# A change to a kernel

A Trainium2 kernel in raw Bass. Each change is traced through the code before it is run; then its result is given, and at the end why.

## The inputs

From the reference program:

~~~python
D_MODEL = 1024
BATCH = 1
SEQ = 256
DEPTH = 2
MIX_WIDTH = D_MODEL
MLA_HEADS = 8
MLA_V = (MIX_WIDTH // 2) // MLA_HEADS
MLA_NOPE = 64
MLA_ROPE = 32
MLA_Q_LORA = D_MODEL // 4
MLA_KV_LORA = D_MODEL // 8
FOX_HEADS = 8
FOX_HEAD_DIM = (MIX_WIDTH // 2) // FOX_HEADS
FOX_W = FOX_HEADS * FOX_HEAD_DIM
IN_SPLITS = (MLA_Q_LORA, MLA_KV_LORA, MLA_ROPE, FOX_W, FOX_W, FOX_W, FOX_HEADS)
IN_COLS = sum(IN_SPLITS)
Q_BLOCK = 128
ROPE_THETA = 10000.0
D_FF = D_MODEL * 7 // 2
N_EXPERTS = 8
TOP_K = 2
EPS = 1e-6
DEPTH_2 = 1
HEAD_DIM = 64
RWKV_HEADS = 8
RWKV_DIM = RWKV_HEADS * HEAD_DIM
LORA_W = 64
LORA_A = 64
LORA_G = 128
RWKV_COLS = 3 * RWKV_DIM + LORA_W + LORA_A + LORA_G
ATTN_PATTERNS = ((128, 1), (512, 4), (2048, 16))
ATTN_HEADS_PER_GROUP = 4
ATTN_HEADS = ATTN_HEADS_PER_GROUP * len(ATTN_PATTERNS)
ATTN_DIM = ATTN_HEADS * HEAD_DIM
ATTN_COLS = 3 * ATTN_DIM
ATTN_OUT_DIM = ATTN_HEADS_PER_GROUP * HEAD_DIM
ROT_DIM = HEAD_DIM // 4
ROPE_THETA_2 = 500000.0
def setup_inputs(seed=0):
    out = dict(first_inputs(seed))
    for name, value in second_inputs(seed + 1).items():
        if name != "x":
            out[name + "_2"] = value
    return out
def setup_inputs(seed=0):
    import zlib
    import numpy as np
    out = dict(_drawn_inputs(seed))
    spreads = {}
    factors = {'q_norm_g': 3.171,
     'norm1_g_2': 2.999,
     'a_gate0_2': 2.722,
     'gn_w_2': 25.458,
     'gn_b_2': 22.396,
     'q_norm_g_2': 6.99,
     'k_norm_g_2': 8.0,
     'b_merge_2': 6.474,
     'b_router_group_2': 33.715,
     'b_router_expert_2': 38.968,
     'norm2_g_2': 7.449}
    for name, (base, spread) in spreads.items():
        noise = np.random.default_rng([zlib.crc32(name.encode()), seed]).standard_normal(out[name].shape)
        drawn = base * np.exp(spread * noise) if base else spread * noise
        out[name] = jnp.asarray(drawn.astype(out[name].dtype))
    for name, factor in factors.items():
        out[name] = (out[name] * factor).astype(out[name].dtype)
    return out
~~~

## The kernel

This version passes the check below. Parts that the changes do not touch are left out, as marked.

~~~python
import itertools
from contextlib import ExitStack, nullcontext
import numpy as np
import concourse.bass as bass
from concourse import mybir
ALU = mybir.AluOpType
ACT = mybir.ActivationFunctionType
F32 = mybir.dt.float32
I32 = mybir.dt.int32
AX = mybir.AxisListType.X
P = 128
D = 1024
DT = D // P
T = 256
TT = T // P
SLOT = 2048
RING, LATE, EXTRA = 14, 2, 4
HEADS = 8
HD = 64
# ... lines 20 to 23 left out
def vector_columns():
    cols = []
# ... lines 26 to 31 left out
    at, out = 0, {}
    for name, n in cols:
        out[name] = slice(at, at + n)
# ... lines 35 to 41 stand in the diff
        out[name] = slice(at, at + n)
        at += n
    return out, at
STRICT, INCL, UNIT, RESET = slice(768, 832), slice(832, 896), slice(896, 960), slice(960, 1216)
# ... lines 46 to 54 left out
TAB, NTAB = table_columns()
# ... lines 56 to 58 left out
    def up(self, k=1):
        self.count += k
        return self.sem, k
    def at(self, n):
        return self.sem, n + self.base
    def last(self):
        return self.sem, self.base + self.count
# ... lines 66 to 90 left out
    def load(self, sp, j, turn=0):
        p = self.order[j % self.slots]
        at = turn * self.n + (self.first + j)
# ... lines 94 to 104 left out
    def ready(self, pe, j, turn=0):
# ... lines 106 to 109 left out
    def done(self, j, turn=0):
        return self.ring.used, turn * self.n + (self.first + j + 1)
class Pieces:
    def __init__(self, room, starts, arrived, used, source, widths, follows=None, turned=0):
        self.room, self.starts, self.arrived, self.used, self.source = room, starts, arrived, used, source
        self.widths, self.n, self.follows, self.turned = widths, len(widths), follows, turned
# ... lines 116 to 119 left out
        at = self.starts[j % len(self.starts)]
        return self.room[:, at:at + self.widths[j]]
    def freed(self, j):
# ... lines 123 to 125 left out
        line = self.ends[j] - self.room.shape[1]
# ... lines 127 to 129 left out
    def load(self, sp, j, turn=0):
# ... lines 131 to 140 left out
    def ready(self, eng, j, turn=0):
        at = (self.turned + turn) * (16 * self.per) + 16 * (j // len(self.arrived) + 1)
        eng.wait_ge(self.arrived[j % len(self.arrived)], at)
        return self.place(j)
    def done(self, j, turn=0):
        return self.used, (self.turned + turn) * self.n + (j + 1)
SHARED = {"turned_ready": "flip_out",
# ... lines 148 to 151 left out
          "g_done": "z_done", "g_out": "z_out", "keys_ready": "kk_step", "key_squares": "state_out",
          "key_sums": "state_done", "key_roots": "inv_out", "prepared": "forget_step", "bonus_ready": "row_out",
          "bonus_sums": "mask_done", "bonus_out": "mask_out", "rot_out": "turn_out", "outer_ready": "act_step",
# ... lines 155 to 161 stand in the diff
        self.counters, self.family = {}, ""
        self.ctx = ctx
        sb = self.persistent
# ... lines 165 to 167 left out
        self.xT = sb("x_chan", [P, DT, T])
        self.hT = sb("h_chan", [P, DT, T])
# ... lines 170 to 174 left out
        self.bank = [ctx.enter_context(nc.psum_tensor(f"bank{i}", [P, 512], F32)) for i in range(8)]
# ... lines 176 to 180 left out
    def open_late(self, ctx):
        room = ctx.enter_context(self.nc.sbuf_tensor("late", [P, (LATE + EXTRA) * SLOT + 6 * T], F32))
# ... lines 183 to 197 left out
    def counter(self, name):
        name = self.family + SHARED.get(name, name)
        if name not in self.counters:
            self.counters[name] = Counter(self.ctx.enter_context(self.nc.semaphore(name)))
        return self.counters[name]
# ... lines 203 to 210 left out
    def t(self, name):
        return self.tab[:, TAB[name]]
def spread(ap, n):
    return ap.unsqueeze(1).broadcast_to([ap.shape[0], n, ap.shape[1]])
# ... lines 215 to 217 left out
    def link(ins):
        ins.then_inc(*sig.up())
        eng.wait_ge(*sig.last())
    return link
def keep_warm(k, bank, n):
    ident = k.t("ident")
    for _ in range(n):
        k.nc.tensor.matmul(bank[:, 0:P], ident, ident, start=True, stop=True)
def dve_modulation(k, dve, loads, slots, l, c_row, product, link, first=0):
# ... lines 227 to 237 left out
ADA_FIRST, ADA_LATE = 8, 12
# ... lines 239 to 247 left out
    small = k.counter("small_arrived")
    act_step = k.counter("act_step")
    x_arrived = k.counter("x_arrived")
    c_row, product = (k.hT[:, i:i + 4, :].rearrange("p t n -> p (t n)") for i in (0, 4))
# ... lines 252 to 293 left out
    def __init__(self, k, square, groups, bank, lead="ones", count=None):
        self.k, self.square, self.groups, self.bank = k, square, groups, bank
# ... lines 296 to 298 left out
        at = 0
        for src, n, _ in self.groups:
# ... lines 301 to 303 left out
        k, at = self.k, 0
# ... lines 305 to 307 left out
                mm = k.nc.tensor.matmul(self.bank[g][:, 0:T], k.t("ones"),
                                        self.square[:, at + t, :], start=(t == 0), stop=(t == n - 1))
# ... lines 310 to 313 left out
        for g, (_, _, width) in enumerate(self.groups):
# ... lines 315 to 326 left out
        self.k, self.bank = k, bank
# ... lines 328 to 330 left out
    def act_square(self, act, i, src, scale=1.0):
# ... lines 332 to 337 left out
        self.k.nc.tensor.matmul(bank[:, 0:T], self.k.t("ones"), self.k.rstd[:, 1 + i % 3, :], start=first, stop=last)\
# ... lines 339 to 351 left out
        ones, rstd = self.k.t("ones"), self.k.rstd
# ... lines 353 to 357 left out
    def act_root(self, act, width=D):
# ... lines 359 to 372 left out
class TokenNorm(StreamNorm):
    def pe_sums(self, pe):
        rstd, last = self.k.rstd, 1 + (DT - 1) % 2
# ... lines 376 to 388 left out
    def pe_router(self, pe, weights, bank, tiles, ready):
        R = weights.shape[2]
# ... lines 391 to 397 left out
def stage_mixer(k, l, loads, nxt, norm, nxt_norm, side=None):
    nc = k.nc
    S = k.counter
    dve_step, act_step = S("dve_step"), S("act_step")
    tile_done, tile_out = S("tile_done"), S("tile_out")
    with ExitStack() as ctx:
        def sb(name, shape, dt=F32):
            return ctx.enter_context(nc.sbuf_tensor(f"{name}{l}", shape, dt))
        qm, km = sb("qm", [P, HEADS, T]), sb("km", [P, HEADS, T])
        qf, kf = sb("qf", [P, HEADS, T]), sb("kf", [P, HEADS, T])
        vm, vf = sb("vm", [P, TT, 512]), sb("vf", [P, TT, 512])
        cos, sin = sb("cos", [P, T]), sb("sin", [P, T])
# ... lines 410 to 412 left out
        cq, ckv, misc = latent[:, 0:2, :], latent[:, 2:3, :], latent[:, 3, :]
        sums = sb("sums", [P, 2, 3 * HEADS])
        oT = k.hT
        sq = score[:, 0, 0:3 * T].rearrange("p (t n) -> p t n", t=3)
# ... lines 417 to 423 stand in the diff
        items += [("value", UKV, t) for t in range(TT)] + [("tile", j, m) for j in range(6, 10) for m in range(2)]
        ends = [n + 1 == len(items) or items[n + 1][1] != items[n][1] for n in range(len(items))]
        def item_done(n):
# ... lines 427 to 433 stand in the diff
            def _(sp):
                sp.dma_start(k.posi[:, :], k.dram["pos1"].partition_broadcast(P)).then_inc(*S("small_arrived").up(16))
                if side is not None:
                    sp.dma_start(ada_c, k.dram["c_row"].partition_broadcast(P)).then_inc(*S("ada_arrived").up(16))
# ... lines 438 to 461 left out
            def _(pe):
                def product(n):
# ... lines 464 to 468 left out
                    if kind == "tile":
                        w = slot_tiles(w)
                        for t in range(DT):
# ... lines 472 to 476 left out
                            else:
                                mm = nc.tensor.matmul(b[:, 0:T], k.hT[:, t, i * P:(i + 1) * P], w[:, t, :],
                                                      start=(t == 0), stop=(t == DT - 1))
# ... lines 480 to 487 stand in the diff
                    else:
# ... lines 489 to 491 left out
                def latent_sums():
                    for g, tiles in enumerate(((0, 1), (2,))):
                        pe.wait_ge(*lat_squares.at(tiles[-1] + 1))
                        for t in tiles:
# ... lines 496 to 508 stand in the diff
                        pe.wait_ge(*lat_ready.at(2))
                    if n == 16:
                        pe.wait_ge(*lat_ready.at(3))
# ... lines 512 to 519 stand in the diff
                if l:
                    norm.act_root(act)
                norm.act_shift(act, k.hT, k.mod[:, l, 0:8])
                if side is not None:
                    act.wait_ge(*S("ada_arrived").at(16))
                    a(ada_c, ada_c, ACT.Silu).then_inc(*act_step.up())
                for n, (kind, j, i) in enumerate(items):
# ... lines 527 to 533 stand in the diff
                        a(vm[:, i, :], b[:, :], ACT.Copy).then_inc(*tile_out.up())
                    elif j < 2:
                        if n < 3:
                            a(sq[:, n, :], b[:, 0:T], ACT.Square).then_inc(*lat_squares.up())
                        a((cq[:, 0, :], cq[:, 1, :], ckv[:, 0, :], misc[:, :])[n], b[:, 0:T], ACT.Copy)\
                            .then_inc(*tile_out.up())
                    elif j < 8:
                        dst, h0, scale = (qf, 2, HD ** -0.5) if j < 4 else (kf, 6, 1.0)
# ... lines 542 to 560 left out
            def _(dve):
# ... lines 562 to 593 left out
                v.tensor_tensor_scan(F, k.t("ones")[0:8, 0:1].broadcast_to([8, T]), lo, 0.0, ALU.mult,
                                     ALU.add).then_inc(*forget_step.up())
                dve.wait_ge(*forget_step.at(3))
                v.tensor_scalar(negF, F, -1.0, None, ALU.mult).then_inc(*forget_step.up())
                modulation(4, 5)
# ... lines 599 to 619 stand in the diff
                    dve_bias(k, l, slice(2 * ADA_FIRST, 2 * (ADA_FIRST + ADA_LATE)), link)
# ... lines 621 to 640 left out
                        pe.wait_ge(*S("tile_out").at(n - 3))
# ... lines 642 to 647 left out
                            mm = nc.tensor.matmul(group_sums[:, t // 4, :], k.t("ones"), sq[:, t, :], start=(t == 0),
                                                  stop=(t % 4 == 3), skip_group_check=True)
# ... lines 650 to 671 left out
                    v.tensor_tensor(part, out_banks[n % 4], inverse, ALU.mult).then_inc(*S("tile_out").up())
                    dve.wait_ge(*S("tile_out").last())
# ... lines 674 to 694 left out
    S = k.counter
# ... lines 696 to 698 left out
    prob_ready, turn_done, turn_out = S("prob_ready"), S("turn_done"), S("turn_out")
# ... lines 700 to 702 left out
    turned = [pT[:, i, :, :].rearrange("p (b h) n -> p b h n", b=2) for i in range(2)]
# ... lines 704 to 720 left out
            def turn(u):
                _, qb, _ = units[u]
                pe.wait_ge(*prob_ready.at(u + 1))
                if u >= 1:
                    pe.wait_ge(*turn_out.at(u))
                for kb in range(qb + 1):
                    for i in range(4):
                        mm = nc.tensor.transpose(k.bank[4 + kb][:, i * P:(i + 1) * P],
                                                 probs[u % 2][:, i, kb * P:(kb + 1) * P], k.t("ident"))
                mm.then_inc(*turn_done.up())
# ... lines 731 to 831 left out
def stage_dense(k, l, loads, nxt, norm, nxt_norm):
    nc = k.nc
    S = k.counter
    pairs = chunk_order(FFN_CHUNKS)
    where = {key: j for j, key in enumerate(pairs)}
    silu_done, hidden_ready, hidden_used = S("silu_done"), S("hidden_ready"), S("hidden_used")
    with ExitStack() as ctx:
        def sb(name, shape):
            return ctx.enter_context(nc.sbuf_tensor(name, shape, F32))
        silu = sb("dense_silu", [P, 2, 2, T])
        hidden = sb("dense_hidden", [P, 2, 2, T])
        c_row, product = sb("ada_c", [P, D]), sb("ada_product", [P, D])
        zeros = sb("zeros", [P, D])
# ... lines 845 to 847 left out
        own = 24 - ADA_FIRST - ADA_LATE
        side = Loads(side_ring, own + 24, 3)
        with nc.Block() as block:
            @block.sync
            def _(sp):
                sp.dma_start(c_row[:, :], k.dram["c_row"].partition_broadcast(P))\
                    .then_inc(*S("small_arrived").up(16))
                side.head(sp)
                sp.wait_ge(*S("pool_step").at(1))
                for i in range(MOE_ROWS // P):
                    sp.dma_start(k.dram["rows"][i * P:(i + 1) * P, :], zeros[:, :]).then_inc(*S("zeroed").up(16))
                for j in range(loads.slots, loads.n):
                    loads.load(sp, j)
                    done = j - loads.slots + 1
# ... lines 862 to 866 left out
            def _(pool):
                nc.gpsimd.memset(zeros[:, :], 0.0).then_inc(*S("pool_step").up())
# ... lines 869 to 950 left out
def stage_route(k, m, norm_gain, shift, norm, loads=None):
    nc = k.nc
    S = k.counter
    E, W, R = m.experts, m.width, m.router_cols
    dve_step, pe_step, act_step = S("dve_step"), S("pe_step"), S("act_step")
    small = m.small
# ... lines 957 to 1005 left out
            nc.tensor.matmul(k.bank[4][:, 0:E], k.t("tri"), m.chosen[:, 0, :], start=True, stop=True)
            nc.tensor.matmul(k.bank[4][:, E:2 * E], k.t("ones"), m.chosen[:, 0, :], start=True, stop=False)
            nc.tensor.matmul(k.bank[4][:, E:2 * E], k.t("tri"), m.chosen[:, 1, :], start=False, stop=True)
            nc.tensor.matmul(k.bank[4][:, 2 * E:3 * E], k.t("ones"), m.chosen[:, 0, :], start=True, stop=False)
            nc.tensor.matmul(k.bank[4][:, 2 * E:3 * E], k.t("ones"), m.chosen[:, 1, :], start=False, stop=True)\
# ... lines 1011 to 1030 left out
                link(v.tensor_reduce(col("at"), idx, AX, ALU.min))
                link(v.tensor_tensor(hot, iota[:, :, 0:n], col("at").broadcast_to([P, TT, n]), ALU.is_equal))
# ... lines 1033 to 1056 left out
                v.tensor_scalar(col("at"), col("m1"), 0.0, None, ALU.mult).then_inc(*S("logit_step").up())
# ... lines 1058 to 1068 left out
    v, small = k.nc.vector, m.small
    iota, idx, at = spread(k.t("iota")[:, 0:n], TT), small["idx"][:, :, 0:n], small["at"][:, :, :]
# ... lines 1071 to 1080 left out
        S = k.counter
# ... lines 1082 to 1087 left out
        self.rows = k.rstd[0:m.router_cols, 1, :]
# ... lines 1089 to 1118 left out
        nc.tensor.matmul(k.bank[4][:, 0:2 * E], k.t("tri"), m.chosen[:, :, :].rearrange("p t e -> p (t e)"), start=True,
                         stop=False, skip_group_check=True)
        nc.tensor.matmul(k.bank[4][:, E:2 * E], k.t("ones"), m.chosen[:, 0, :], start=False, stop=True,
                         skip_group_check=True).then_inc(*self.counts_done.up())
        for tok in range(TT):
            mm = nc.tensor.matmul(k.bank[0][:, 0:E], k.t("ones"), m.chosen[:, tok, :], start=(tok == 0),
                                  stop=(tok == TT - 1))
# ... lines 1126 to 1129 left out
        E, R, G, bias = m.experts, m.router_cols, 4, self.k.router_b
# ... lines 1131 to 1155 left out
        v.tensor_scalar(col["at"], col["m1"], 0.0, None, ALU.mult).then_inc(*self.logit_step.up())
# ... lines 1157 to 1169 left out
    small = m.small
    w, w1, hot1, hot2 = small["w"][:, :, :], small["w1"][:, :, :], small["hot1"][:, :, :], small["hot2"][:, :, :]
# ... lines 1172 to 1180 left out
def pick_slots(k, m, experts, link):
    W, n = m.width, experts.stop - experts.start
    for t in range(TT):
        own = m.pick[:, t, experts.start * W:experts.stop * W].rearrange("p (e w) -> p e w", e=n)
        last = k.nc.vector.tensor_tensor(own, spread(k.t("iota")[:, 1:W + 1], n), spread_last(m.place[:, t, experts], W),
                                         ALU.is_equal)
        if t < TT - 1 or experts.start:
            link(last)
        else:
            last.then_inc(*k.counter("picks_ready").up())
def pick_rest(k, m, first, link):
    pick_slots(k, m, slice(first, m.experts), link)
    k.nc.vector.memset(m.pick[:, :, m.experts * m.width:m.experts * m.width + P], 0.0)\
        .then_inc(*k.counter("picks_ready").up())
def gate_slots(k, m, dve):
    batches = m.experts * m.width // m.block // 4
    for t in range(TT):
        if t > 0 and m.gated[t] is m.gated[0]:
            dve.wait_ge(*k.counter("turn_done").at(t * batches))
        k.nc.vector.tensor_tensor(m.gated[t].rearrange("p (e w) -> p e w", e=m.experts),
                                  m.pick[:, t, 0:m.experts * m.width].rearrange("p (e w) -> p e w", e=m.experts),
                                  spread_last(m.gates[:, t, :], m.width), ALU.mult)\
            .then_inc(*k.counter("mask_ready").up())
def gate_turns(k, m, pe, t, banks):
    B, batches = m.block, m.experts * m.width // m.block // 4
    pe.wait_ge(*k.counter("mask_ready").at(t + 1))
    for b in range(batches):
        n = t * batches + b
        if n >= len(banks):
            pe.wait_ge(*k.counter("turn_out").at(n - len(banks) + 1))
        for i in range(4):
            mm = k.nc.tensor.transpose(banks[n % len(banks)][0:B, i * P:(i + 1) * P],
                                       m.gated[t][:, (4 * b + i) * B:(4 * b + i + 1) * B], k.t("ident"))
        mm.then_inc(*k.counter("turn_done").up())
def gate_out(k, m, act, t, banks):
    B, batches = m.block, m.experts * m.width // m.block // 4
    for b in range(batches):
        n = t * batches + b
        act.wait_ge(*k.counter("turn_done").at(n + 1))
        k.nc.scalar.activation(m.gate_t[0:B, 4 * b:4 * b + 4, t * P:(t + 1) * P],
                               banks[n % len(banks)][0:B, :].rearrange("p (g n) -> p g n", g=4), ACT.Copy)\
            .then_inc(*k.counter("turn_out").up())
# ... lines 1223 to 1225 left out
TILE = 32
QUADS = P // TILE
QUAD_SLOTS = 32
MOE_ROWS = 8 * 96
WIDE, NARROW = 512, 384
# ... lines 1231 to 1242 left out
class BlockWork:
    def __init__(self, k, m, loads, looped):
        S = k.counter
        self.k, self.m, self.loads, self.looped = k, m, loads, looped
        self.picked, self.xg_ready = S("picked"), S("xg_ready")
        self.silu_done, self.hidden_ready = S("silu_done"), S("hidden_ready")
        self.turned_ready = S("turned_ready")
        self.rows_arrived = None if looped else S("rows_arrived")
        self.y_ready, self.spread_done, self.acc_done = S("y_ready"), S("spread_done"), S("acc_done")
        bank = k.bank
        self.gate_bank, self.up_bank = bank[0:3], bank[3:6]
# ... lines 1254 to 1269 left out
    def pe_spread(self, pe, g):
        m, W = self.m, self.m.width
        pe.wait_ge(*self.y_ready.at(g * 2 + 2))
        for q in range(4):
            pe.wait_ge(*self.acc_done.at(g * 4 + max(q - 1, 0)))
            for i in range(2):
                mm = self.k.nc.tensor.matmul(self.spread_bank[q % 2][:, i * T:(i + 1) * T],
                                             m.y[:, (2 * q + i) * P:(2 * q + i + 1) * P],
                                             m.gate_t[0:W, g, :] if isinstance(g, int) else
                                             m.gate_t[0:W, bass.ds(g, 1), :], start=True, stop=True)
            mm.then_inc(*self.spread_done.up())
    def pe_project(self, pe, g, first, banks, width, depth=range(DT)):
        for t in depth:
            w = self.loads.ready(pe, first + t, g).rearrange("p (i n) -> p i n", i=QUADS)
            for r in range(self.blocks):
                for i in range(QUADS):
                    mm = self.k.nc.tensor.matmul(banks[r][i * TILE:(i + 1) * TILE, 0:width],
                                                 self.m.xg[:, r, t * TILE:(t + 1) * TILE], w[:, i, :], start=(t == 0),
                                                 stop=(t == DT - 1))
            mm.then_inc(self.loads.used, 1)
# ... lines 1290 to 1301 left out
    def pe_expert(self, pe, g, gates, last):
# ... lines 1303 to 1324 stand in the diff
            if looped and j in (35, 36) and not last:
                self.pe_gather(pe, g + 1, j - 35)
            if j == 40:
                pe.wait_ge(*self.turned_ready.at(g * 6 + 6))
# ... lines 1329 to 1331 left out
    def act_expert(self, act, g, gates):
        k, m = self.k, self.m
        for c in range(2):
            act.wait_ge(*self.loads.done(7 + 16 * c, g))
            act.wait_ge(*self.hidden_ready.at(g * 6 + 3 * c))
            for r in range(self.blocks):
# ... lines 1338 to 1352 stand in the diff
                                                self.sum_bank[r][q * TILE:(q + 1) * TILE, :])
        last.then_inc(*y_ready.up())
    def dve_take(self, dve, g, half):
        dve.wait_ge(*self.picked.at(g * 2 + (half + 1)))
        own = self.m.xg[:, :, :].rearrange("p r (t n) -> p t r n", t=DT)[:, 4 * half:4 * half + 4]
        self.k.nc.vector.tensor_copy(own, self.gather_bank[half][:, 0:4 * self.m.width].rearrange(
            "p (t r n) -> p t r n", t=4, r=self.blocks)).then_inc(*self.xg_ready.up())
    def dve_turn_rows(self, dve, g):
        m = self.m
        dve.wait_ge(*self.rows_arrived.at(16 * QUADS * g))
# ... lines 1363 to 1366 left out
    def load_rows(self, sp, g):
        k, m, W = self.k, self.m, self.m.width
        if g == 1:
            sp.wait_ge(*k.counter("scattered").at(32 * TT))
        sp.wait_ge(*self.xg_ready.at(g * 2))
        for q in range(QUADS):
            rows = k.dram["rows"][g * W:(g + 1) * W, q * T:(q + 1) * T].rearrange("(r i) n -> i r n", i=TILE)
            sp.dma_start(m.x_rows[q * TILE:(q + 1) * TILE, :, :], rows).then_inc(*self.rows_arrived.up(16))
    def dve_collect(self, dve, g):
        acc = self.m.acc
        for q in range(4):
            dve.wait_ge(*self.spread_done.at(g * 4 + (q + 1)))
# ... lines 1379 to 1387 stand in the diff
                dve.wait_ge(*self.silu_done.at(g * 6 + (3 * c + r + 1)))
                v.tensor_tensor(m.hidden[:, r, 0:self.span[c]], m.silu[:, r, 0:self.span[c]],
                                self.up_bank[r][:, 0:self.span[c]], ALU.mult).then_inc(*self.hidden_ready.up())
            for r in range(self.blocks):
                dve.wait_ge(*self.hidden_ready.at(g * 6 + (3 * c + r + 1)))
                f0 = c * WIDE
                v.transpose(m.turned[:, r, f0:f0 + self.span[c]], m.hidden[:, r, 0:self.span[c]])\
                    .then_inc(*self.turned_ready.up())
        if not last and self.looped:
            self.dve_take(dve, g + 1, 0)
            self.dve_take(dve, g + 1, 1)
        elif not last:
            self.dve_turn_rows(dve, g + 1)
def row_places(k, m, link):
    v, small, W, E = k.nc.vector, m.small, m.width, m.experts
# ... lines 1403 to 1413 left out
def stage_blocks(k, m, loads, head, again, family, residual_gate, nxt_norm):
    nc = k.nc
    S = k.counter
    W, G = m.width, m.experts
    main = BlockWork(k, m, loads, False)
# ... lines 1419 to 1421 left out
    k.family = ""
# ... lines 1423 to 1429 stand in the diff
    turns = TT * (m.experts * W // m.block // 4)
    per_round = {"picked": 2 * (G + 1), "xg_ready": 2 * (G + 1), "silu_done": 6 * G, "hidden_ready": 6 * G,
                 "turned_ready": 6 * G, "y_ready": 2 * G, "spread_done": 4 * G, "acc_done": 4 * G,
# ... lines 1433 to 1436 left out
    with nc.Block() as block:
# ... lines 1438 to 1455 left out
        def _(pool):
            pool.wait_ge(*S("rows_placed").at(1))
            for t in range(TT):
                for r in range(2):
# ... lines 1460 to 1465 stand in the diff
                main.pe_gather(pe, 0, half)
# ... lines 1467 to 1469 left out
            with pe.If(fullest > W):
                pe.wait_ge(first.y_ready.sem, 2)
                for q in range(4):
                    pe.wait_ge(first.acc_done.sem, 1 + max(q - 1, 0))
# ... lines 1474 to 1488 left out
            for q in range(4):
# ... lines 1490 to 1492 left out
                mm.then_inc(*main.spread_done.up())
# ... lines 1494 to 1500 left out
        def _(act):
            for g in range(G):
# ... lines 1503 to 1508 stand in the diff
                main.act_sums_out(act, G - 1, first.y_ready)
# ... lines 1510 to 1527 left out
        def _(dve):
# ... lines 1529 to 1533 left out
            main.dve_take(dve, 0, 0)
# ... lines 1535 to 1553 stand in the diff
            k.family = family
            more_link = linker(dve, k.counter("dve_step"))
            k.family = ""
            with dve.If(fullest > W):
# ... lines 1558 to 1561 left out
                for q in range(4):
                    dve.wait_ge(first.spread_done.sem, q + 1)
# ... lines 1564 to 1577 left out
                dve.wait_ge(first.acc_done.sem, 5 + 4 * G * len(more))
                add_gated(more_link)
                more_link(v.memset(m.acc[:, :, :], 0.0))
                for r in range(3):
                    more_link(v.tensor_copy(main.sum_bank[r], m.acc[:, 0, :]))
                k.family = family
                v.memset(m.mark[:, 7:8], 0.0).then_inc(*k.counter("rounds_over").up())
# ... lines 1585 to 1591 stand in the diff
                if t >= 2:
# ... lines 1593 to 1598 left out
class LaneWork:
# ... lines 1600 to 1614 left out
    def at(self, j, g):
        return (j, g) if self.looped else (g * self.per_group + j, 0)
    def own(self, x, t, g):
        L = self.lanes
        return x[:, t, g * L:(g + 1) * L] if isinstance(g, int) else x[:, t, bass.ds(g * L, L)]
    def dve_pick(self, dve, g):
        k, m, W, L = self.k, self.m, self.m.width, self.lanes
# ... lines 1622 to 1692 left out
    def pe_spread(self, pe, g, quarters):
        m = self.m
        for q in quarters:
            if q == 0:
                pe.wait_ge(*self.turn_out.at(g + 1))
            if q % 2 == 0:
                pe.wait_ge(*self.y_ready.at(g * 2 + (q // 2 + 1)))
            pe.wait_ge(*self.acc_done.at(g * 4 + max(q - 1, 0)))
            for i in range(2):
                mm = self.k.nc.tensor.matmul(self.spread_bank[q % 2][:, i * T:(i + 1) * T],
                                             m.y[:, (2 * q + i) * P:(2 * q + i + 1) * P], m.gate_t[:, :],
                                             start=True, stop=True)
            mm.then_inc(*self.spread_done.up())
# ... lines 1706 to 1737 left out
    def dve_collect(self, dve, g, quarters):
        xT = self.k.xT
        for q in quarters:
            dve.wait_ge(*self.spread_done.at(g * 4 + (q + 1)))
            self.k.nc.vector.tensor_tensor(xT[:, 2 * q:2 * q + 2, :],
                                           self.spread_bank[q % 2][:, :].rearrange("p (t n) -> p t n", t=2),
                                           xT[:, 2 * q:2 * q + 2, :], ALU.add).then_inc(*self.acc_done.up())
def stage_lanes(k, m, loads, again, family, out, route):
# ... lines 1746 to 1749 left out
    G = m.experts // main.lanes
# ... lines 1751 to 1852 left out
class Mixture:
    def __init__(self, k, ctx, name, experts, width, router_name, router_cols, grouped, h_tok=None):
# ... lines 1855 to 1858 left out
        def sb(n, shape, dt=F32):
            return ctx.enter_context(k.nc.sbuf_tensor(f"{name}_{n}", shape, dt))
        E = experts
# ... lines 1862 to 1875 left out
        else:
            self.pick = sb("pick", [P, TT, E * width + P])
            self.gate_t = sb("gate_t", [P, E * width // self.block, T])
            self.acc = sb("acc", [P, DT, T])
            blocks = width // TILE
# ... lines 1881 to 1887 stand in the diff
            own = [spare[:, t * E * width:(t + 1) * E * width] for t in range(2048 // (E * width))]
            self.gated = own[0:TT] if len(own) > 1 else own * TT
def stage_wide_mixture(k, m, gain, shift, loads, nxt, residual_gate, norm, nxt_norm):
    nc = k.nc
    stage_route(k, m, gain, shift, norm)
    def head(sp):
        for j in range(nxt.slots):
            sp.wait_ge(*loads.done(32 + j, m.experts - 1))
# ... lines 1896 to 1919 left out
        def sb(name, shape, dt=F32):
            return ctx.enter_context(nc.sbuf_tensor(f"hyb_{name}", shape, dt))
# ... lines 1922 to 2259 left out
            def turn(i):
                pe.wait_ge(*prob_ready.at(i + 1))
                if i >= 1:
                    pe.wait_ge(*turn_out.at(i))
                for j in range(6):
                    mm = nc.tensor.transpose(k.bank[4 + j // 3][:, (j % 3) * P:(j % 3 + 1) * P],
                                             score[i % 3][:, j * P:(j + 1) * P], k.t("ident"))
                mm.then_inc(*turn_done.up())
# ... lines 2268 to 2551 left out
        def product(bank, a, b, first=True, last=True):
            for n in range(8):
                for half in range(2):
                    rows = head_slice(half)
                    mm = nc.tensor.matmul(bank[rows, n, :], a(rows, n), b(rows, n), start=first and n == 0,
                                          stop=last, skip_group_check=True)
            return mm
# ... lines 2559 to 2822 left out
def ffn_slots(gate, up, down, chunks_per_group):
    E, _, F = gate.shape
# ... lines 2825 to 2830 left out
def lane_slots(gate, up, down, width):
    E, _, F = gate.shape
# ... lines 2833 to 2843 left out
def block_pieces(gate, up, down):
    E = gate.shape[0]
# ... lines 2846 to 2853 left out
def tables():
    t = np.zeros((P, NTAB), np.float32)
    p = np.arange(P)
    t[:, TAB["ident"]] = np.eye(P)
# ... lines 2858 to 2868 stand in the diff
            rot2[h + 8 + i, h + i] = -1
            rot2[h + i, h + 8 + i] = 1
# ... lines 2871 to 2876 stand in the diff
        t[h:h + 16, TAB["freq2"].start] = np.tile(f2, 2)
    t[:, TAB["causal"]] = np.where(p[None, :] <= p[:, None], 0, NEG)
    t[:, TAB["iota"]] = p[None, :]
# ... lines 2880 to 2903 left out
def kernel(**inputs):
# ... lines 2905 to 2908 left out
    def put(name, a):
        cols = columns(a)
# ... lines 2911 to 2928 left out
    def mixer(l):
        w = x["w_in"][l]
        cut = np.cumsum([256, 128, 32, 512, 512, 512, 8])
        cq, ckv, kr, fq, fk, fv, fl = np.split(w, cut[:-1], axis=1)
# ... lines 2933 to 2942 stand in the diff
        add(head[4:8])
# ... lines 2944 to 2958 left out
    dram = {n: nc.dram_tensor(n, a.shape, mybir.dt.from_np(a.dtype), kind="ExternalInput").ap()
            for n, a in arrays.items()}
    dram["rows"] = nc.dram_tensor("rows", (MOE_ROWS + T, D), F32, kind="Internal").ap()
# ... lines 2962 to 2987 left out
~~~

## The check

Each version is built for the chip and then run in the instruction-level simulator with its race detector on. The run must end, and the outputs must be finite and agree with the reference within bounds. A version can fail by a data race, a semaphore race, a deadlock, NaN or inf, wrong values, a read of memory that it has not written, or a refusal by the build. The simulator fills memory that was never written with NaN and refuses most reads of bytes that still belong to an earlier tile.

## Change 1, to the kernel above

~~~diff
--- before.py
+++ after.py
@@ -35,7 +35,7 @@
         at += n
     return out, at
 def table_columns():
-    cols = [("ident", 128), ("ones", 128), ("heads2", 128), ("tri", 128), ("rot1", 128), ("rot2", 128),
+    cols = [("ident", 128), ("ones", 128), ("heads2", 128), ("tri", 128), ("rot2", 128),
             ("freq1", 1), ("freq2", 1), ("causal", 128), ("iota", 128), ("eps", 1), ("row", 1)]
     at, out = 0, {}
     for name, n in cols:
@@ -155,7 +155,8 @@
           "lora_arrived": "ada_arrived", "tab2_arrived": "x_arrived", "router_arrived": "ada_arrived",
           "logits_turned": "rot_done", "inverse_ready": "kk_step", "tok_turned": "z_done", "tok_ready": "z_out",
           "counts_done": "state_done", "totals_done": "y_done", "zeroed": "forget_moved", "rows_placed": "forget_step",
-          "rows_arrived": "x_arrived"}
+          "rows_arrived": "x_arrived", "sums_stored": "ada_arrived", "rows_mixed": "kk_step", "rows_turned": "z_done",
+          "rows_added": "z_out"}
 class Core:
     def __init__(self, nc, ctx, dram):
         self.nc, self.dram = nc, dram
@@ -417,7 +418,7 @@
         ada_c, ada_product = score[:, 0, D:2 * D], pT[:, 1, :, :].rearrange("p h n -> p (h n)")
         scratch = score[:, 1, :].rearrange("p (t n) -> p t n", t=DT)
         z, lo, e, F, negF = (scratch[0:8, i, :] for i in (3, 4, 5, 6, 7))
-        banks, rot_banks, lat_sums = k.bank[1:6], k.bank[6:8], k.bank[0]
+        banks, lat_sums = k.bank[1:6], k.bank[0]
         NB = len(banks)
         items = [("tile", j, m) for j in range(4) for m in range(2)]
         items += [("query", UQ, h) for h in range(HEADS)] + [("key", UKV, h) for h in range(HEADS)]
@@ -427,7 +428,6 @@
             return loads.done(items[n][1]) if ends[n] else tile_done.at(n + 1 - sum(ends[:n]))
         lat_squares, lat_sum, lat_var = S("squares_ready"), S("sums_ready"), S("var_ready")
         lat_root, lat_ready = S("lat_root"), S("lat_ready")
-        rot_done, rope_ready = S("rot_done"), S("rope_ready")
         forget_step, forget_moved = S("forget_step"), S("forget_moved")
         with nc.Block() as block:
             @block.sync
@@ -480,8 +480,7 @@
                     elif kind == "query":
                         w = w.rearrange("p (t h m) -> p t h m", t=2, h=HEADS)
                         for t in range(2):
-                            mm = nc.tensor.matmul(b[0:96, 0:T], w[:, t, i, 0:96], cq[:, t, :], start=(t == 0),
-                                                  stop=(t == 1))
+                            mm = nc.tensor.matmul(b[:, 0:T], w[:, t, i, :], cq[:, t, :], start=(t == 0), stop=(t == 1))
                     elif kind == "key":
                         mm = nc.tensor.matmul(b[0:64, 0:T], w[:, i * HD:(i + 1) * HD], ckv[:, 0, :], start=True,
                                               stop=True)
@@ -496,13 +495,6 @@
                             mm = nc.tensor.matmul(lat_sums[:, g * T:(g + 1) * T], k.t("ones"), sq[:, t, :],
                                                   start=(t == tiles[0]), stop=(t == tiles[-1]))
                     mm.then_inc(*lat_sum.up())
-                def turn(i):
-                    pe.wait_ge(*tile_out.at(10 + 2 * i if i < 4 else 4))
-                    if i >= 2:
-                        pe.wait_ge(*rope_ready.at(i - 1))
-                    src = qm[64:96, 2 * i:2 * i + 2, :] if i < 4 else misc[64:96, :]
-                    nc.tensor.matmul(rot_banks[i % 2][64:96, 0:512 if i < 4 else T], k.t("rot1")[64:96, 64:96], src,
-                                     start=True, stop=True).then_inc(*rot_done.up())
                 keep_warm(k, k.bank[7], 10 if l else 5)
                 for n in range(len(items)):
                     if n == 8:
@@ -512,8 +504,6 @@
                     product(n)
                     if n == 4:
                         latent_sums()
-                    if 27 <= n < 32:
-                        turn(n - 27)
             @block.scalar
             def _(act):
                 a = nc.scalar.activation
@@ -527,7 +517,7 @@
                     act.wait_ge(*item_done(n))
                     b = banks[n % NB]
                     if kind == "query":
-                        a(qm[0:96, i, :], b[0:96, 0:T], ACT.Copy, scale=96 ** -0.5).then_inc(*tile_out.up())
+                        a(qm[:, i, :], b[:, 0:T], ACT.Copy, scale=96 ** -0.5).then_inc(*tile_out.up())
                     elif kind == "key":
                         a(km[0:64, i, :], b[0:64, 0:T], ACT.Copy).then_inc(*tile_out.up())
                     elif kind == "value":
@@ -599,21 +589,18 @@
                 modulation(6, 7, 8)
                 dve.wait_ge(*S("trig_ready").at(1))
                 for i in range(5):
-                    dve.wait_ge(*rot_done.at(i + 1))
-                    b = rot_banks[i % 2]
                     if i < 4:
-                        swapped = b[64:96, :].rearrange("p (h n) -> p h n", h=2)
-                        x = qm[64:96, 2 * i:2 * i + 2, :]
+                        dve.wait_ge(*tile_out.at(10 + 2 * i))
+                        swapped, x = (qm[rows, 2 * i:2 * i + 2, :] for rows in (slice(96, 128), slice(64, 96)))
                         turned = scratch[64:96, 3:5, :]
-                        link(v.tensor_tensor(turned, swapped, spread(sin[64:96, :], 2), ALU.mult))
+                        link(v.tensor_tensor(turned, swapped, spread(sin[96:128, :], 2), ALU.mult))
                         link(v.tensor_tensor(x, x, spread(cos[64:96, :], 2), ALU.mult))
-                        v.tensor_tensor(x, x, turned, ALU.add).then_inc(*rope_ready.up())
-                        dve.wait_ge(*rope_ready.last())
+                        link(v.tensor_tensor(x, x, turned, ALU.add))
                         if i < 3:
                             modulation(9 + i)
                     else:
                         turned, own = scratch[64:96, 3, :], scratch[64:96, 4, :]
-                        link(v.tensor_tensor(turned, b[64:96, 0:T], sin[64:96, :], ALU.mult))
+                        link(v.tensor_tensor(turned, misc[96:128, :], sin[96:128, :], ALU.mult))
                         link(v.tensor_tensor(own, misc[64:96, :], cos[64:96, :], ALU.mult))
                         v.tensor_tensor(km[64:96, :, :], spread(own, HEADS), spread(turned, HEADS), ALU.add)
                 if side is not None:
@@ -1303,22 +1290,24 @@
         k, m, looped = self.k, self.m, self.looped
         pe.wait_ge(*self.xg_ready.at(g * 2 + 2))
         self.pe_project(pe, g, 0, self.gate_bank, WIDE)
-        if not looped and not gates:
-            self.pe_spread(pe, g - 1)
-        pe.wait_ge(*self.acc_done.at(g * 4))
+        if looped:
+            pe.wait_ge(*self.acc_done.at(g * 4))
         if gates:
-            gate_turns(k, m, pe, 0, self.gate_banks)
-            self.pe_project(pe, g, 8, self.up_bank, WIDE, range(4))
-            gate_turns(k, m, pe, 1, self.gate_banks)
-            self.pe_project(pe, g, 8, self.up_bank, WIDE, range(4, DT))
-            pe.wait_ge(*k.counter("turn_out").at(4))
-        else:
-            self.pe_project(pe, g, 8, self.up_bank, WIDE)
+            self.pe_last_gate(pe)
+        self.pe_project(pe, g, 8, self.up_bank, WIDE)
+        if last:
+            self.pe_turn_mixed(pe, 0)
         pe.wait_ge(*self.silu_done.at(g * 6 + 3))
         self.pe_project(pe, g, 16, self.gate_bank, NARROW)
+        if last:
+            self.pe_turn_mixed(pe, 1)
         pe.wait_ge(*self.hidden_ready.at(g * 6 + 3))
         self.pe_project(pe, g, 24, self.up_bank, NARROW)
         pe.wait_ge(*self.turned_ready.at(g * 6 + 3))
+        if gates:
+            pe.wait_ge(*k.counter("turn_out").at(1))
+        if last:
+            pe.wait_ge(*k.counter("rows_added").at(4))
         for j in range(32, 46):
             if j == 35:
                 pe.wait_ge(*self.hidden_ready.at(g * 6 + 6))
@@ -1338,15 +1327,79 @@
                 k.nc.scalar.activation(m.silu[:, r, 0:self.span[c]], self.gate_bank[r][:, 0:self.span[c]], ACT.Silu)\
                     .then_inc(*self.silu_done.up())
             if gates and c == 0:
-                for t in range(TT):
-                    gate_out(k, m, act, t, self.gate_banks)
+                act.wait_ge(*k.counter("turn_done").at(1))
+                k.nc.scalar.activation(m.gate_t[0:m.width, m.experts - 1, :], self.gate_banks[0][0:m.width, 0:T],
+                                       ACT.Copy).then_inc(*k.counter("turn_out").up())
+    def dve_last_gate(self, dve, link):
+        k, m, e, W = self.k, self.m, self.m.experts - 1, self.m.width
+        pick_slots(k, m, slice(e, e + 1), link)
+        for t in range(TT):
+            k.nc.vector.tensor_tensor(m.pick[:, t, W:2 * W], m.pick[:, t, e * W:(e + 1) * W],
+                                      m.gates[:, t, e:e + 1].broadcast_to([P, W]), ALU.mult)\
+                .then_inc(*k.counter("mask_ready").up())
+    def pe_last_gate(self, pe):
+        k, m, W = self.k, self.m, self.m.width
+        pe.wait_ge(*k.counter("mask_ready").at(1 + TT))
+        for t in range(TT):
+            mm = k.nc.tensor.transpose(self.gate_banks[0][0:W, t * P:(t + 1) * P], m.pick[:, t, W:2 * W], k.t("ident"))
+        mm.then_inc(*k.counter("turn_done").up())
+    def pool_fetch_sums(self, pool):
+        k, m = self.k, self.m
+        pool.wait_ge(*k.counter("sums_stored").at(16 * (m.experts - 1)))
+        for t in range(TT):
+            for r in range(2):
+                k.nc.gpsimd.indirect_dma_start(m.chosen_sums[r][:, t, :], None, k.dram["rows"][:, :],
+                                               bass.IndirectOffsetOnAxis(ap=m.row_int[:, t, r:r + 1], axis=0))\
+                    .then_inc(*k.counter("scattered").up(16))
+    def dve_row_weights(self, link):
+        m, v = self.m, self.k.nc.vector
+        line = float((m.experts - 1) * m.width) + 0.5
+        for r, w in enumerate(("w1", "w")):
+            link(v.scalar_tensor_tensor(m.row_w[:, :, r:r + 1], m.row_at[:, :, r:r + 1], line, m.small[w][:, :, :],
+                                        ALU.is_lt, ALU.mult))
+    def dve_mix_sums(self, dve, link):
+        k, m, v = self.k, self.m, self.k.nc.vector
+        one, two = m.chosen_sums
+        dve.wait_ge(*k.counter("scattered").at(2 * 32 * TT))
+        for t in range(TT):
+            link(v.tensor_scalar(one[:, t, :], one[:, t, :], m.row_w[:, t, 0:1], None, ALU.mult))
+            v.scalar_tensor_tensor(one[:, t, :], two[:, t, :], m.row_w[:, t, 1:2], one[:, t, :], ALU.mult, ALU.add)\
+                .then_inc(*k.counter("rows_mixed").up())
+    def pe_turn_mixed(self, pe, t):
+        k, one = self.k, self.m.chosen_sums[0]
+        pe.wait_ge(*k.counter("rows_mixed").at(t + 1))
+        for q in range(2):
+            if t > 0:
+                pe.wait_ge(*k.counter("rows_added").at(q + 1))
+            for i in range(4):
+                mm = k.nc.tensor.transpose(self.gate_banks[q][:, i * P:(i + 1) * P],
+                                           one[:, t, (4 * q + i) * P:(4 * q + i + 1) * P], k.t("ident"))
+            mm.then_inc(*k.counter("rows_turned").up())
+    def dve_add_mixed(self, dve, gate):
+        k = self.k
+        for t, q in itertools.product(range(TT), range(2)):
+            dve.wait_ge(*k.counter("rows_turned").at(2 * t + q + 1))
+            for i in range(4):
+                own = k.xT[:, 4 * q + i, t * P:(t + 1) * P]
+                last = k.nc.vector.scalar_tensor_tensor(own, self.gate_banks[q][:, i * P:(i + 1) * P],
+                                                        gate[:, 4 * q + i:4 * q + i + 1], own, ALU.mult, ALU.add)
+            last.then_inc(*k.counter("rows_added").up())
+    def act_store_sums(self, act, g):
+        act.wait_ge(*self.y_ready.at(g * 2 + 2))
+        W = self.m.width
+        self.k.nc.scalar.dma_start(self.k.dram["rows"][g * W:(g + 1) * W, :], self.m.y[:, :])\
+            .then_inc(*self.k.counter("sums_stored").up(16))
     def act_sums_out(self, act, g, y_ready):
+        if not self.looped and g > 0:
+            act.wait_ge(*self.k.counter("sums_stored").at(16 * g))
         act.wait_ge(*self.loads.done(45, g))
         for r, q in itertools.product(range(self.blocks), (2, 3)):
             last = self.k.nc.scalar.activation(self.m.y[r * TILE:(r + 1) * TILE, q * T:(q + 1) * T],
                                                self.sum_bank[r][q * TILE:(q + 1) * TILE, :], ACT.Copy)
         last.then_inc(*y_ready.up())
     def dve_sums_out(self, dve, g, y_ready):
+        if not self.looped and g > 0:
+            dve.wait_ge(*self.k.counter("sums_stored").at(16 * g))
         dve.wait_ge(*self.loads.done(45, g))
         for r, q in itertools.product(range(self.blocks), (0, 1)):
             last = self.k.nc.vector.tensor_copy(self.m.y[r * TILE:(r + 1) * TILE, q * T:(q + 1) * T],
@@ -1379,9 +1432,11 @@
             self.k.nc.vector.tensor_tensor(acc[:, 2 * q:2 * q + 2, :],
                                            self.spread_bank[q % 2][:, :].rearrange("p (t n) -> p t n", t=2),
                                            acc[:, 2 * q:2 * q + 2, :], ALU.add).then_inc(*self.acc_done.up())
-    def dve_expert(self, dve, g, last):
+    def dve_expert(self, dve, g, last, between=None):
         v, m = self.k.nc.vector, self.m
         for c in range(2):
+            if c and between is not None:
+                between()
             dve.wait_ge(*self.loads.done(15 + 16 * c, g))
             dve.wait_ge(*self.turned_ready.at(g * 6 + 3 * c))
             for r in range(self.blocks):
@@ -1423,7 +1478,7 @@
     tail_bank = [k.bank[i] for i in (5, 4, 3, 2)]
     final_sq = [m.silu[:, r, 0:T] for r in range(3)]
     final_ready, final_used = S("final_ready"), S("final_used")
-    main_primed = [main.hidden_ready, main.turned_ready, main.acc_done]
+    main_primed = [main.hidden_ready, main.turned_ready]
     more_primed = [first.hidden_ready, first.turned_ready, first.acc_done]
     for c in main_primed:
         c.prime()
@@ -1460,6 +1515,7 @@
                     nc.gpsimd.indirect_dma_start(k.dram["rows"][:, :], bass.IndirectOffsetOnAxis(
                         ap=m.row_int[:, t, r:r + 1], axis=0), m.h_tok[:, t, :], None)\
                         .then_inc(*S("scattered").up(16))
+            main.pool_fetch_sums(pool)
         @block.tensor
         def _(pe):
             for half in range(2):
@@ -1503,6 +1559,7 @@
                 main.act_expert(act, g, g == 0)
                 if g + 1 < G:
                     main.act_sums_out(act, g, main.y_ready)
+                    main.act_store_sums(act, g)
             nc.scalar.activation(k.rstd[:, 0, 0:1], k.t("eps"), ACT.Sqrt)
             fullest = act.value_load(m.fullest_int[0:1, 0:1], min_val=0, max_val=T)
             with act.If(fullest > W):
@@ -1535,19 +1592,17 @@
             main.dve_take(dve, 0, 1)
             dve.wait_ge(*S("rows_placed").at(1))
             gate_weights(k, m, link)
-            pick_rest(k, m, 1, link)
-            gate_slots(k, m, dve)
+            main.dve_last_gate(dve, link)
+            main.dve_row_weights(link)
             def add_gated(link):
                 for t in range(DT):
                     link(v.scalar_tensor_tensor(k.xT[:, t, :], m.acc[:, t, :], residual_gate[:, t:t + 1],
                                                 k.xT[:, t, :], ALU.mult, ALU.add))
             for g in range(G):
-                if g > 0:
-                    main.dve_collect(dve, g - 1)
                 if g + 1 == G:
-                    dve.wait_ge(*main.acc_done.last())
-                    add_gated(link)
-                main.dve_expert(dve, g, g + 1 == G)
+                    main.dve_mix_sums(dve, link)
+                main.dve_expert(dve, g, g + 1 == G,
+                                (lambda: main.dve_add_mixed(dve, residual_gate)) if g + 1 == G else None)
                 if g + 1 < G:
                     main.dve_sums_out(dve, g, main.y_ready)
             fullest = dve.value_load(m.fullest_int[0:1, 0:1], min_val=0, max_val=T)
@@ -1585,7 +1640,7 @@
                 k.family = ""
             main.dve_sums_out(dve, G - 1, main.y_ready)
             for t in range(DT):
-                dve.wait_ge(*main.spread_done.at((G - 1) * 4 + t // 2 + 1))
+                dve.wait_ge(*main.spread_done.at(t // 2 + 1))
                 v.scalar_tensor_tensor(k.xT[:, t, :], tail_bank[t // 2][:, (t % 2) * T:(t % 2 + 1) * T],
                                        residual_gate[:, t:t + 1], k.xT[:, t, :], ALU.mult, ALU.add)\
                     .then_inc(*S("x_out").up())
@@ -1881,7 +1936,9 @@
             self.xg, self.y = sb("xg", [P, blocks, DT * TILE]), sb("y", [width, D])
             self.x_rows = sb("x_rows", [P, blocks, DT * TILE])
             self.row_at, self.row_int = sb("row_at", [P, TT, 2]), sb("row_int", [P, TT, 2], I32)
-            self.spare_row = sb("spare_row", [P, TT, 1])
+            self.spare_row, self.row_w = sb("spare_row", [P, TT, 1]), sb("row_w", [P, TT, 2])
+            self.chosen_sums = [x[:, :, :].rearrange("p t n -> p (t n)").rearrange("p (t n) -> p t n", t=TT)
+                                for x in (k.hT, self.acc)]
             self.silu, self.hidden = sb("silu", [P, blocks, WIDE]), sb("hidden", [P, blocks, WIDE])
             self.turned = sb("turned", [P, blocks, WIDE + NARROW])
             spare = k.hT[:, :, :].rearrange("p t n -> p (t n)")
@@ -2858,11 +2915,6 @@
     t[:, TAB["ones"]] = 1
     t[:, TAB["heads2"]] = (p[:, None] // HD == p[None, :] // HD)
     t[:, TAB["tri"]] = (p[:, None] <= p[None, :])
-    rot1 = np.zeros((P, P), np.float32)
-    for i in range(16):
-        rot1[64 + 16 + i, 64 + i] = -1
-        rot1[64 + i, 64 + 16 + i] = 1
-    t[:, TAB["rot1"]] = rot1
     rot2 = np.zeros((P, P), np.float32)
     for h in (0, HD):
         for i in range(8):
@@ -2871,6 +2923,7 @@
     t[:, TAB["rot2"]] = rot2
     f1 = np.float32(10000.0) ** (-np.arange(16, dtype=np.float32) / np.float32(16))
     t[64:96, TAB["freq1"].start] = np.tile(f1, 2)
+    t[96:128, TAB["freq1"].start] = np.concatenate([-f1, f1])
     f2 = np.float32(500000.0) ** (-(np.arange(8, dtype=np.float32) * np.float32(2.0 / 16)))
     t[:, TAB["freq2"].start] = 0
     for h in (0, HD):
@@ -2933,10 +2986,12 @@
         misc = np.zeros((D, P), w.dtype)
         misc[:, 0:8] = fl
         misc[:, 64:96] = kr
+        misc[:, 96:112], misc[:, 112:128] = kr[:, 16:32], kr[:, 0:16]
         head = slots_of(np.concatenate([cq, ckv, misc, fq, fk, fv], axis=1))
         add(head[0:4])
         uq = np.zeros((P, 2, HEADS, P), w.dtype)
         uq[:, :, :, 0:96] = x["w_uq"][l].reshape(2, P, HEADS, 96).transpose(1, 0, 2, 3)
+        uq[:, :, :, 96:112], uq[:, :, :, 112:128] = uq[:, :, :, 80:96], uq[:, :, :, 64:80]
         add(uq.reshape(1, P, SLOT))
         ukv = x["w_ukv"][l].reshape(P, HEADS, 2, HD).transpose(0, 2, 1, 3).reshape(P, 1024)
         add(np.concatenate([ukv, np.zeros_like(ukv)], axis=1).reshape(1, P, SLOT))
~~~

### Trace

1. The hunks, in order.
   - `table_columns`: drops `rot1`, so later columns move down by 128.
   - `SHARED`: four new names on `ada_arrived`, `kk_step`, `z_done`, `z_out`.
   - `stage_mixer`: `rot_banks`, `turn`, `rot_done` and `rope_ready` go. Query products and copies use 128 rows. DVE reads the swapped halves from `qm[96:128]` and `misc[96:128]`.
   - `act_expert`/`pe_expert`: gate turning shrinks to one expert (`pe_last_gate`), per-expert spreading goes, `pe_turn_mixed` enters the last expert.
   - New methods: store sums to `rows`, gather them by token into `chosen_sums`, weight, transpose and add to `xT`.
   - `stage_blocks`: `acc_done` no longer primed for main; pool fetches; DVE drops `pick_rest`, `gate_slots` and `dve_collect`; tail waits use `spread_done.at(t // 2 + 1)`.
   - `Mixture`: `row_w` and the `chosen_sums` views of `hT` and `acc`.
   - `tables` and packing: `freq1` rows 96 to 127, swapped columns in `misc` and `uq`.

2. Is the rotation the same? The old table gave output i = -x[16+i] and output 16+i = x[i]. Now `uq[..., 96:112]` copies columns 80:96 and `112:128` copies 64:80. Frequencies `[-f1, f1]` give sine signs minus, then plus. The key rows follow the same pattern. The values agree, provided the left-out trig lines fill `sin[96:128]`.

3. Is the query read ordered? Items 8 to 15 are queries, and each ACT copy increments `tile_out`. For i=0 the wait is 10, covering items 8 and 9; for i=3 it is 16. `misc` is item 3, so the same wait covers it. `tensor_tensor(turned, swapped, sin[96:128])` has both SBUF inputs in quadrant 3; the next two operations have theirs in quadrant 2. The Trainium skill's Vector hang condition needs two inputs starting in different quadrants, so it does not arise. Each operation that feeds the next goes through `link`, which waits on completion. This closes.

4. Do the table columns stay consistent? Named reads go through `TAB`. `STRICT` to `RESET` are constants up to 1216, while the old `NTAB` was 768+2+256+2 = 1028, so those slices index something wider than this table alone. The user is left out; nothing printed makes it a fault.

5. Sum store against scatter. `rows[0:96]` is scattered by pool and later overwritten by `act_store_sums(0)`. Can the store overtake the scatter? It waits `y_ready.at(2)`, which needs `dve_sums_out(0)`. That follows `dve_expert(0)`, whose end calls `dve_turn_rows(1)`, waiting on `rows_arrived`. `load_rows` for g=1 issues only after `scattered` reaches 64. The chain is complete.

6. `y` reuse. `act_sums_out(g)` and `dve_sums_out(g)` wait `sums_stored.at(16*g)`. At g=1 that is 16, store 0 complete; at g=7 it is 112, all seven. Each wait is the full sum of the increments so far, so no partial DMA count can meet it. The fetch also waits 112, and its four gathers take `scattered` from 64 to 128, the value in `2 * 32 * TT`.

7. Row weights. `line` is 7*96 + 0.5 = 672.5. With one-based `row_at`, expert 6 ends at 672 and expert 7 begins at 673, which splits correctly. Zero-based values would admit expert 7's first row. `pick_slots` compares places with `iota[:, 1:W + 1]`, so places are one-based, but the lines forming `row_at` are left out.

8. Last-gate scratch. The DVE writes `pick[:, t, 96:192]`, apart from expert 0's `0:96` and expert 7's `672:768`. PE transposes into `gate_banks[0][0:96]`, ACT copies to `gate_t[0:96, 7, :]`, and PE waits `turn_out.at(1)`. One `turn_done` increment meets `turn_done.at(1)`, and one `turn_out` increment meets the PE. Those two agree.

9. Now `mask_ready`. `pe_last_gate` waits:
   `pe.wait_ge(*k.counter("mask_ready").at(1 + TT))`, which is 3 with TT = 2.
   The increments are in `dve_last_gate`: one per t, so 2. Who gives the third?
   `pick_slots(k, m, slice(7, 8), link)` takes `if t < TT - 1 or experts.start`; with start 7 it links for both t and increments neither `picks_ready` nor `mask_ready`. `dve_row_weights` uses only `link`.

10. Could an earlier instruction have raised `mask_ready` once, for example if `picks_ready` shared its semaphore, expert 0's pick supplying 1? `SHARED` is partly left out, so test it on the passing code. There `gate_slots` increments once per t and `gate_turns` waits `at(t + 1)`: 1, then 2. One extra earlier increment would let `at(1)` pass before `gated[0]` was written. PE reaches `gate_turns` after `xg_ready` 2, which `dve_take` gives before `gate_weights` and `gate_slots`, and the old `acc_done.at(0)` wait is primed. No printed wait there would order PE behind the gating write; the read of `gated[0]` would be a race. As that code passes, its count before gating is zero relative to `at`. The changed code prints no new earlier increment: expert 0's pick and `gate_weights` are unchanged, and the new `SHARED` names map elsewhere. So the total is 2 against 3.

11. Can a later increment release PE? PE stands in expert 0 after the first gate projection, before slots 8 to 15. DVE goes on to `dve_expert(0)` and waits `loads.done(15, 0)`, which needs PE to use those slots. ACT finishes its silu pieces, then waits `turn_done.at(1)`, which PE gives only after the mask wait. Pool waits for `sums_stored` 112, which needs ACT. All four stand still.

12. The remaining places are later than that. `pe_turn_mixed(1)` waits `rows_added.at(q + 1)`, so t=0 reads of each bank precede its reuse. DVE adds run in `between`, after c=0, so they do not depend on the later PE wait for `rows_added.at(4)`. The tail's `spread_done.at(1..4)` matches four increments, since spreading now happens once. `chosen_sums` reuses `hT` and `acc`; their other uses in the overflow branch are partly left out.

13. Weighing. The mask count stops every schedule in expert 0, before the gather or the mixing. Column placement, sine rows and one-based rows rest on unseen lines and show no fault. The remaining doubt is a hidden `mask_ready` increment, which step 10 argues against. The forecast is a hang with PE waiting for a third `mask_ready` increment.

Verdict before the run: it deadlocks (chance of passing: 20 in 100).

### Result

The version deadlocked.

~~~text
DeadlockException: Deadlock detected!
simulate(): machine quiescent with 41 timeline(s) still parked — deadlock:
  core 0 I-13915: parked on SemWait { wait: SyncWait { sync_type: semaphore, id: 172, ant_name: Some("turn_done"), wait_mode: sem_ge_imm, wait_value: Some(21), wait_reg: None }, receive_overhead_ns: 8 }
  core 0 I-14272: parked on SemWait { wait: SyncWait { sync_type: semaphore, id: 145, ant_name: Some("wide_used"), wait_mode: sem_ge_imm, wait_value: Some(16), wait_reg: None }, receive_overhead_ns: 11 }
  core 0 I-4047: parked on SemWait { wait: SyncWait { sync_type: semaphore, id: 145, ant_name: Some("wide_used"), wait_mode: sem_ge_imm, wait_value: Some(9), wait_reg: None }, receive_overhead_ns: 0 }
  core 0 I-5744: parked on SemWait { wait: SyncWait { sync_type: semaphore, id: 154, ant_name: Some("ada_arrived"), wait_mode: sem_ge_imm, wait_value: Some(144), wait_reg: None }, receive_overhead_ns: 8 }
  core 0 I-5888: parked on SemWait { wait: SyncWait { sync_type: semaphore, id: 188, ant_name: Some("mask_ready"), wait_mode: sem_ge_imm, wait_value: Some(4), wait_reg: None }, receive_overhead_ns: 29 }
[cut]
~~~

## Trying a fix

Step 9 found it: PE's `mask_ready` 4 is `at(1 + TT)`, 3, on a base of 1, while `dve_last_gate` raises it only to 3. ACT's `turn_done` 21 and DVE's `wide_used` 16 follow. The wait must count the TT gating writes, `at(TT)`.

~~~diff
--- before.py
+++ after.py
@@ -1340,5 +1340,5 @@
     def pe_last_gate(self, pe):
         k, m, W = self.k, self.m, self.m.width
-        pe.wait_ge(*k.counter("mask_ready").at(1 + TT))
+        pe.wait_ge(*k.counter("mask_ready").at(TT))
         for t in range(TT):
             mm = k.nc.tensor.transpose(self.gate_banks[0][0:W, t * P:(t + 1) * P], m.pick[:, t, W:2 * W], k.t("ident"))
~~~

The two linked gating writes now meet PE's wait, and the full count still orders both transposes after both writes. The transposes then release ACT, and the up projection releases DVE. No space or increment is added. The remaining risk is a fault this hang hid: the row gather, the reuse of `hT` and `acc`, or a left-out wait that relied on the removed `pick_rest` or `acc_done` priming. The printed counts for those agree. Chance of passing: 86 in 100.

The patched version passed the check.

The pass confirms that `at(TT)` ends the stall and that the storing, gathering and mixing behind it run within the bounds on these inputs; the patched version was not run on a chip. The patch cures the fault: PE still waits for both gating writes, and no overlap or part of the change is given up. The forecast's "The printed counts for those agree" reaches too far: waits on `picks_ready`, which lost the increment of `pick_rest`, are left out. The gating writes are not linked, as the try has it: the pick writes go through `link`, and the gating writes raise `mask_ready`, which PE waits on.

## Why change 1 failed

The deciding rule comes from the code: a wait must not exceed the increments that can reach it. Before the change these lines were protected by `gate_turns`, which waits `at(t + 1)` against the one increment per `t` in `gate_slots`. A chip would hang too, since the Trainium skill's hang page lists unsatisfiable semaphore waits as a cause (not run).

The trace in hindsight. Steps 9 to 11 decided it, and they hold. The printed wait value does not contradict the "2 against 3" of step 10, since `at` adds the base; that the run ends parked on this wait settles that step's open doubt about a hidden extra increment. Steps 2 and 7 rested on left-out trig and `row_at` lines, and step 4 on an unseen user of the table slices. The first result leaves all three open, because the run stalled in expert 0 and gave no outputs to compare; the pass of the patched version supports all three, as the patch does not touch their lines. The trace named no second fault, and the run showed none.

To carry over. When a change touches a wait or the increments that it counts, count every increment that can reach that semaphore since its base, following each branch such as `or experts.start`.
